# A change to a kernel

A Trainium2 kernel in raw Bass. Each change is traced through the code before it is run; then its result is given, and at the end why.

## The inputs

From the reference program:

~~~python
D_MODEL = 1024
BATCH = 1
SEQ = 1024
DEPTH = 1
DEC_BATCH = 8
DEC_SEQ = 1
PAST_LEN = 512
PAGE_SIZE = 128
BR_WIDTH = 512
N_BRANCH = 4
DN_HEADS = 4
DN_DK = 128
DN_DV = 128
DN_QKV = 2 * DN_HEADS * DN_DK + DN_HEADS * DN_DV
DN_CHUNK = 64
CONV_W = 4
LRU_WIDTH = 512
LRU_BLOCKS = 8
LRU_BW = LRU_WIDTH // LRU_BLOCKS
LRU_C = 8.0
FOX_HEADS = 4
FOX_HD = 128
Q_BLOCK = 128
FOX_F_BIAS = 3.0
MEM_TOKENS = 256
MEM_HEADS = 4
MEM_HD = 128
EPS = 1e-6
F32 = jnp.float32
IN_SIZES = (
    DN_QKV, DN_HEADS * DN_DV, DN_HEADS, DN_HEADS,
    LRU_WIDTH, LRU_WIDTH,
    FOX_HEADS * FOX_HD, FOX_HEADS * FOX_HD, FOX_HEADS * FOX_HD, FOX_HEADS, FOX_HEADS * FOX_HD,
    MEM_HEADS * MEM_HD, MEM_HEADS * MEM_HD,
    N_BRANCH * D_MODEL)
IN_OFFSETS = tuple(int(o) for o in np.cumsum(IN_SIZES)[:-1])
N_IN = int(sum(IN_SIZES))
FOX_F_OFF = int(sum(IN_SIZES[:9]))
kernel_name = 'hybrid_gdn_rglru_fox_mem_step'
~~~

The reference program's inputs, by name, type and shape:

~~~text
x_prompt: float32 [1, 1024, 1024]
x_sample: float32 [8, 1, 1024]
cache_fox_k: float32 [1, 40, 128, 4, 128]
cache_fox_v: float32 [1, 40, 128, 4, 128]
cache_fox_logf: float32 [1, 40, 128, 4]
cache_mem_k: float32 [1, 8, 256, 4, 128]
cache_mem_v: float32 [1, 8, 256, 4, 128]
state_dn: float32 [1, 8, 4, 128, 128]
state_dn_conv: float32 [1, 8, 3, 1536]
state_lru_h: float32 [1, 8, 512]
state_lru_conv: float32 [1, 8, 3, 512]
page_table: int32 [8, 4]
mem_prompt: float32 [1, 256, 1024]
norm_w: float32 [1, 1024]
w_in: float32 [1, 1024, 10252]
b_in: float32 [1, 10252]
dn_conv_w: float32 [1, 4, 1536]
dn_A_log: float32 [1, 4]
dn_dt_bias: float32 [1, 4]
dn_onorm_w: float32 [1, 128]
lru_conv_w: float32 [1, 4, 512]
lru_conv_b: float32 [1, 512]
lru_w_r: float32 [1, 8, 64, 64]
lru_b_r: float32 [1, 512]
lru_w_i: float32 [1, 8, 64, 64]
lru_b_i: float32 [1, 512]
lru_lambda: float32 [1, 512]
fox_qn_w: float32 [1, 128]
fox_kn_w: float32 [1, 128]
mem_norm_w: float32 [1, 1024]
w_mem_kv: float32 [1, 1024, 1024]
mem_qn_w: float32 [1, 128]
mem_kn_w: float32 [1, 128]
w_branch: float32 [1, 4, 512, 1024]
w_out: float32 [1, 1024, 1024]
~~~

## The kernel

This version passes the check below. Parts that the changes do not touch are left out, as marked.

~~~python
from contextlib import ExitStack
import concourse.bass as bass
from concourse import mybir
F32 = mybir.dt.float32
F32R = mybir.dt.float32r
I32 = mybir.dt.int32
I8 = mybir.dt.int8
ALU = mybir.AluOpType
ACT = mybir.ActivationFunctionType
AX = mybir.AxisListType
P = 128
D = 1024
KD = D // P
SEQ = 1024
# ... lines 15 to 21 left out
CH = 128
NCH = SEQ // CH
# ... lines 24 to 88 left out
class Kernel:
    def __init__(self, nc, ins, outs, ctx):
# ... lines 91 to 106 left out
        self.ps = ctx.enter_context(nc.psum_tensor("ps", [P, 8, 512], F32))
# ... lines 108 to 115 left out
        self.at_load = self.at_hi = self.at_lo = 0
# ... lines 117 to 147 left out
    def loads(self, sp, upto):
        for t in range(self.at_load, min(upto, len(self.tiles))):
            src, nk, _ = self.tiles[t]
            if t >= 2:
                sp.wait_ge(self.w_lo, t - 1)
            sp.dma_start(self.raw[:, t % 2, 0:nk], src).then_inc(self.w_loaded[t % 2], 16)
            self.at_load = t + 1
# ... lines 155 to 191 left out
def setup(K):
    nc, i = K.nc, K.i
    with ExitStack() as c:
# ... lines 195 to 224 left out
        with nc.Block(no_gpsimd_drain=True) as block:
            @block.sync
            def _(sp):
# ... lines 228 to 232 left out
                K.loads(sp, 2)
# ... lines 234 to 284 left out
                        K.hL[:, k, 0:SEQ].rearrange("p (a b) -> p a b", a=2), K.ps[:, q:q + 2, :], w,
                        K.hH[:, k, 0:SEQ].bitcast(F32).rearrange("p (a b) -> p a b", a=2), ALU.mult, ALU.subtract)
                    dve.scalar_tensor_tensor(K.hL[:, k, SEQ:TOK], K.ps[:, q + 2, 0:NB], w,
                                             K.hH[:, k, SEQ:TOK].bitcast(F32), ALU.mult,
                                             ALU.subtract).then_inc(lo, 1)
            @block.tensor
            def _(pe):
                pe.wait_ge(made, 3)
                pe.wait_ge(par_in, 16 * len(par_dmas))
                pe.transpose(K.ps[:, 6, 0:NBROW], BR[:], K.ident[0:NBROW, 0:NBROW])
                pe.transpose(K.ps[:, 6, 128:128 + NPROW], PR[:], K.ident[0:NPROW, 0:NPROW])
                for t in range(12):
                    pe.transpose(K.ps[:, 7, 24 * t:24 * t + 24], ST[:, t * P:(t + 1) * P], K.ident[0:24, 0:24])
                for t in range(4):
                    last = pe.transpose(K.ps[:, 7, 288 + 32 * t:320 + 32 * t], SL[:, t * P:(t + 1) * P],
                                        K.ident[0:32, 0:32])
                last.then_inc(tabT, 1)
                pe.wait_ge(scaled, 9)
                for k in range(KD):
                    q = 3 * (k % 2)
                    if k >= 2:
                        pe.wait_ge(lo, k - 1)
                    for t in range(TT8):
                        pe.transpose(K.ps[:, q + t // 4, (t % 4) * P:(t % 4 + 1) * P], X[:, t, k * P:(k + 1) * P],
                                     K.ident[:])
                    pe.transpose(K.ps[:, q + 2, 0:NB], X[0:NB, TT8, k * P:(k + 1) * P],
                                 K.ident[0:NB, 0:NB]).then_inc(xT, 1)
class SmallColumns:
    DNA, FF, DNB = 0, 32, 64
    M = 96
    def __init__(self, K, sb):
        M = self.M
        self.K = K
        self.W, self.WH, self.WL = sb("sw", [P, KD, M]), sb("swH", [P, KD, M], F32R), sb("swL", [P, KD, M], F32R)
        self.col = sb("sw_cols", [M, 8])
        self.Z, self.SP = sb("sz", [M, TOK]), sb("ssp", [M, TOK])
        self.T1, self.U, self.S, self.S2 = (K.merged[0:M, H + x] for x in range(4))
        self.SC, self.MK = sb("s_scan", [M, SEQ]), sb("s_mask", [M, SEQ])
        self.EX = sb("s_exp", [M, NB])
        self.VT = sb("s_value_rows", [P, TT8 + 1, M])
        self.N = {x: K.sem("small_" + x) for x in
                  ("loaded", "prep", "split", "done", "z", "t1", "u", "val", "beta", "tr", "moved", "out",
                   "rows_out")}
    def pool(self, pool):
        W, col, MK, prep = self.W, self.col, self.MK, self.N["prep"]
        pool.memset(W[:], 0.0)
        pool.memset(col[:], 0.0)
        pool.memset(MK[:], 1.0).then_inc(prep, 1)
        pool.wait_ge(prep, 1)
        pool.memset(MK[0:32].rearrange("p (a b) -> p a b", b=CH)[:, :, 0:1], 0.0)
        pool.memset(col[0:32, 3:4], 1.0)
        pool.memset(col[32:64, 3:4], -1.0)
        pool.memset(col[64:96, 3:4], -1.0).then_inc(prep, 1)
        pool.wait_ge(prep, 2)
    def sync_loads(self, sp):
        i, col, loaded = self.K.i, self.col, self.N["loaded"]
        sp.wait_ge(self.N["prep"], 2)
        for name, r in (("dn_a", self.DNA), ("ff", self.FF), ("dn_b", self.DNB)):
            a = OFF[name]
            sp.dma_start(self.W[:, :, r:r + 4], i["w_in"][0, :, a:a + 4].rearrange("(k p) c -> p k c", p=P)
                         ).then_inc(loaded, 16)
            sp.dma_start(col[r:r + 4, 0:1], i["b_in"][0, a:a + 4].rearrange("(c a) -> c a", a=1)
                         ).then_inc(loaded, 16)
        sp.dma_start(col[0:4, 1:2], i["dn_dt_bias"][0].rearrange("(c a) -> c a", a=1)).then_inc(loaded, 16)
        sp.dma_start(col[0:4, 2:3], i["dn_A_log"][0].rearrange("(c a) -> c a", a=1)).then_inc(loaded, 16)
    def sync_stores(self, sp):
        K, VT, SC, EX, rows_out = self.K, self.VT, self.SC, self.EX, self.N["rows_out"]
        DNA, FF, DNB = self.DNA, self.FF, self.DNB
        sp.wait_ge(self.N["out"], 1)
        for t in range(TT8):
            K.store(sp, K.o["fox_logf"][0, 0, t * P:(t + 1) * P], VT[:, t, FF:FF + 4])
        K.store(sp, K.o["fox_logf_s"][0, :, 0], VT[0:NB, TT8, FF:FF + 4])
        sp.dma_start(K.d_rows[0], SC[DNA:DNA + 4]).then_inc(rows_out, 16)
        sp.dma_start(K.d_rows[1], SC[FF:FF + 4]).then_inc(rows_out, 16)
        sp.dma_start(K.d_rows[2], SC[DNB:DNB + 4]).then_inc(rows_out, 16)
        sp.dma_start(K.d_ab[0], EX[DNA:DNA + 4]).then_inc(rows_out, 16)
        sp.dma_start(K.d_ab[1], EX[DNB:DNB + 4]).then_inc(rows_out, 16)
        sp.dma_start(K.d_lf, VT[0:NB, TT8, FF:FF + 4]).then_inc(rows_out, 16)
        sp.wait_ge(rows_out, 96)
        sp.dma_start(K.alpha[:].rearrange("p a h b -> p (a h b)"),
# ... lines 365 to 376 stand in the diff
                       scale=col[:, 3:4], bias=col[:, 4:5]).then_inc(N["z"], 1)
        act.wait_ge(N["t1"], 1)
        act.activation(self.U, self.T1, ACT.Exp).then_inc(N["u"], 1)
    def act_beta(self, act):
        N, DNB = self.N, self.DNB
        act.wait_ge(N["val"], 2)
        act.activation(self.SC[DNB:DNB + 32], self.SP[DNB:DNB + 32, 0:SEQ], ACT.Exp)
        act.activation(self.EX[:], self.SP[:, SEQ:TOK], ACT.Exp).then_inc(N["beta"], 1)
    def act_turned(self, act):
        K, N, M, VT = self.K, self.N, self.M, self.VT
        pair = lambda: K.ps[:, 6:8, 0:4 * M].rearrange("p a (b m) -> p a b m", m=M)
        act.wait_ge(N["tr"], 1)
        for t in range(TT8):
            last = act.activation(K.TK[:, t], K.ps[:, 6 + t // 4, (t % 4) * M:(t % 4 + 1) * M].rearrange(
                "p (g m) -> p g m", g=3)[:, :, 0:H], ACT.Identity)
        last.then_inc(N["moved"], 1)
        act.wait_ge(N["tr"], 2)
        act.activation(VT[:, 0:TT8].rearrange("p (a b) m -> p a b m", a=2), pair(), ACT.Identity
                       ).then_inc(N["moved"], 1)
        act.wait_ge(N["tr"], 3)
        act.activation(VT[0:NB, TT8], K.ps[0:NB, 6, 0:M], ACT.Identity).then_inc(N["out"], 1)
    def dve(self, dve):
        N, col, Z, T1, SP, SC = self.N, self.col, self.Z, self.T1, self.SP, self.SC
        v = self.K.V(dve)
        dve.wait_ge(N["split"], 1)
        dve.tensor_tensor(self.WL[:], self.W[:], self.WH[:].bitcast(F32), ALU.subtract).then_inc(N["split"], 1)
        v.do(dve.scalar_tensor_tensor(col[:, 4:5], col[:, 0:1], col[:, 3:4], col[:, 1:2], ALU.mult, ALU.add))
        dve.tensor_scalar(col[:, 5:6], col[:, 5:6], -1.0, None, ALU.mult).then_inc(N["split"], 1)
        dve.wait_ge(N["split"], 3)
        dve.wait_ge(N["z"], 1)
        v.do(dve.tensor_scalar(T1, Z[:], -1.0, None, ALU.mult))
        dve.tensor_tensor(T1, T1, Z[:], ALU.min).then_inc(N["t1"], 1)
        dve.wait_ge(N["u"], 1)
        log1p_exp(v, Z[:], self.U, self.S, self.S2, SP[:])
        dve.tensor_scalar(SP[:], SP[:], col[:, 5:6], None, ALU.mult).then_inc(N["val"], 1)
        dve.wait_ge(N["val"], 1)
        dve.tensor_tensor_scan(SC[:], self.MK[:], SP[:, 0:SEQ], 0.0, ALU.mult, ALU.add).then_inc(N["val"], 1)
    def pe_logits(self, pe):
        K, N = self.K, self.N
        pe.wait_ge(N["split"], 2)
        for k in range(KD):
            for n, (w, x) in enumerate(((self.WH, K.hH), (self.WH, K.hL), (self.WL, K.hH))):
                for g in range(3):
                    last = pe.matmul(K.ps[0:self.M, 3 + g, 0:G3], w[:, k], x[:, k, g * G3:(g + 1) * G3],
                                     start=(k == 0 and n == 0), stop=(k == KD - 1 and n == 2))
        last.then_inc(N["done"], 1)
    def pe_turn(self, pe):
        K, N, M = self.K, self.N, self.M
        pe.wait_ge(N["beta"], 1)
        for x, SRC in enumerate((self.SC, self.SP)):
            if x:
                pe.wait_ge(N["moved"], x)
            for t in range(TT8):
                last = pe.transpose(K.ps[:, 6 + t // 4, (t % 4) * M:(t % 4 + 1) * M], SRC[:, t * P:(t + 1) * P],
                                    K.ident[0:M, 0:M])
            last.then_inc(N["tr"], 1)
        pe.wait_ge(N["moved"], 2)
        pe.transpose(K.ps[0:NB, 6, 0:M], self.SP[:, SEQ:TOK], K.ident[0:M, 0:M]).then_inc(N["tr"], 1)
def conv_tiles(K, t0, n, name, state0, par, silu, OUT, tag, prompt_out, sample_out,
               masks=None, squares=0, small=False):
    nc = K.nc
    PAD = CONV - 1
    taps = PROW[name]
    end_lo = t0 + n if masks else t0 + n + 1
    with ExitStack() as c:
        sb = lambda n_, s, d=F32: c.enter_context(nc.sbuf_tensor(tag + n_, s, d))
        XI = sb("_in", [P, 2, PAD + TOK])
        TH = sb("_th", [P, 2, TOK]) if silu else None
        XL = sb("_last", [P, n, PAD + NB])
        XR = sb("_last_rows", [PAD + NB, n * P])
        SQ = sb("_sq", [P, 2, SEQ]) if squares else None
        padded, conv, th, fin = (K.sem(tag + x) for x in ("_padded", "_conv", "_tanh", "_silu"))
        sq, sums = K.sem(tag + "_sq"), K.sem(tag + "_sums")
        last_cols, last_tr, last_ev = (K.sem(tag + x) for x in ("_lastc", "_lastt", "_laste"))
        def tap(j, t):
            return par[:, taps + j * n + t:taps + j * n + t + 1]
        small = SmallColumns(K, lambda n_, s, d=F32: c.enter_context(nc.sbuf_tensor(n_, s, d))) if small else None
        with nc.Block(no_gpsimd_drain=True) as block:
            @block.sync
            def _(sp):
                if small:
                    small.sync_loads(sp)
                    K.loads(sp, t0 + 5)
                    small.sync_stores(sp)
                K.loads(sp, t0 + n if masks else t0 + n + 2)
                sp.wait_ge(last_ev, 1)
                K.store(sp, K.o[prompt_out][0, 0], XR[0:PAD])
                K.store(sp, K.o[sample_out][0, :, 2], XR[PAD:PAD + NB])
                sp.wait_ge(K.stored, K.n_stored)
            @block.gpsimd
            def _(pool):
                if small:
                    small.pool(pool)
                pool.memset(XI[:, :, 0:PAD], 0.0).then_inc(padded, 1)
                if masks:
                    for x in range(15):
                        K.split_lo(pool, min(t0 + 1 + x, t0 + n))
                        masks.part(pool, x)
                K.split_lo(pool, end_lo)
# ... lines 476 to 482 stand in the diff
                        K.split_hi(act, min(t + 2, end_lo))
                        act.wait_ge(K.tile_done, t + 1)
                        if j >= 2:
                            act.wait_ge(conv, j - 1)
# ... lines 487 to 495 stand in the diff
                        if j >= 3:
                            act.wait_ge(fin, j - 2)
                        act.activation(TH[:, (j - 1) % 2], OUT(j - 1), ACT.Tanh).then_inc(th, 1)
                    if 2 <= j < squares + 2:
                        act.wait_ge(fin, j - 1)
                        if j >= 4:
                            act.wait_ge(sums, j - 3)
                        act.activation(SQ[:, j % 2], OUT(j - 2)[:, 0:SEQ], ACT.Square).then_inc(sq, 1)
                act.wait_ge(last_tr, 1)
                act.activation(XR[:].rearrange("p (a b) -> p a b", b=512),
                               K.ps[0:PAD + NB, 0:n // 4, :], ACT.Identity).then_inc(last_ev, 1)
            @block.vector
            def _(dve):
                v = K.V(dve)
                if small:
                    small.dve(dve)
                dve.wait_ge(padded, 1)
                for j in range(n + 1):
                    if j < n:
                        dve.wait_ge(*K.emptied(t0 + j))
                        x, y = XI[:, j % 2], OUT(j)[:, 0:SEQ]
                        xs, ys = XI[:, j % 2, PAD + SEQ:], OUT(j)[:, SEQ:TOK]
                        st = K.convs[:, state0 + j, 0:24].rearrange("p (b j) -> p j b", j=PAD)
                        if silu:
                            v.step(dve.tensor_scalar(y, x[:, PAD:PAD + SEQ], tap(3, j), None, ALU.mult))
                            v.step(dve.tensor_scalar(ys, xs, tap(3, j), None, ALU.mult))
                        else:
                            cb = K.par[:, PROW["lru_conv_b"] + j:PROW["lru_conv_b"] + j + 1]
                            v.step(dve.tensor_scalar(y, x[:, PAD:PAD + SEQ], tap(3, j), cb, ALU.mult, ALU.add))
                            v.step(dve.tensor_scalar(ys, xs, tap(3, j), cb, ALU.mult, ALU.add))
                        v.step(dve.tensor_copy(XL[:, j], x[:, SEQ:SEQ + PAD + NB]))
                        for k in range(PAD):
                            v.wait()
                            v.step(dve.scalar_tensor_tensor(y, x[:, k:k + SEQ], tap(k, j), y, ALU.mult, ALU.add))
                            ins = dve.scalar_tensor_tensor(ys, st[:, k], tap(k, j), ys, ALU.mult, ALU.add)
                            if k == PAD - 1:
                                ins.then_inc(conv, 1)
                            else:
                                v.step(ins)
                    if silu and j >= 1:
                        dve.wait_ge(th, j)
                        dve.scalar_tensor_tensor(OUT(j - 1), TH[:, (j - 1) % 2], 1.0, OUT(j - 1), ALU.add,
                                                 ALU.mult).then_inc(fin, 1)
                if not silu:
# ... lines 540 to 553 stand in the diff
                            x = (j - 3) * TT8 + t
                            last = pe.matmul(K.ps[:, 6, x:x + 1], SQ[:, (j - 1) % 2, t * P:(t + 1) * P], K.ones[:],
                                             start=True, stop=True)
                        last.then_inc(sums, 1)
                pe.wait_ge(conv, n)
                pe.wait_ge(*K.emptied(t0 + n - 1))
                for j in range(n):
                    last = pe.transpose(K.ps[0:PAD + NB, j // 4, (j % 4) * P:(j % 4 + 1) * P], XL[:, j], K.ident[:])
                last.then_inc(last_tr, 1)
CONV_OF = {"dn_conv_w": "dn_qkv", "lru_conv_w": "lru_x"}
class Side:
    def sync_first(self, sp): pass
    def sync_part(self, sp, j): pass
    def sync_last(self, sp): pass
    def sync_stores(self, sp): pass
    def pool_first(self, pool): pass
    def act_first(self, act): pass
    def act_before(self, act, j): pass
    def act_after(self, act, j): pass
    def act_last(self, act): pass
    def dve_first(self, dve): pass
    def dve_part(self, dve, j): pass
    def dve_last(self, dve): pass
    def pe_part(self, pe, j, k): pass
    def pe_last(self, pe): pass
def gate_branch(K, t0, name, G, tag, side=None):
    nc = K.nc
    with ExitStack() as c:
        sb = lambda n_, s, d=F32: c.enter_context(nc.sbuf_tensor(tag + n_, s, d))
        TH = sb("_gth", [P, TOK])
        th, silu = K.sem(tag + "_gth"), K.sem(tag + "_silu")
        with nc.Block(no_gpsimd_drain=True) as block:
            @block.sync
            def _(sp):
                K.loads(sp, t0 + 2)
                if side:
                    side.sync_first(sp)
                for j in range(2):
                    K.loads(sp, t0 + 3 + j)
                    if side:
                        side.sync_part(sp, j)
                if side:
                    side.sync_last(sp)
                K.loads(sp, t0 + 4 + 2)
                if side:
                    side.sync_stores(sp)
                    sp.wait_ge(K.stored, K.n_stored)
            @block.gpsimd
            def _(pool):
                if side:
                    side.pool_first(pool)
                K.split_lo(pool, t0 + 4 + 1)
            @block.scalar
            def _(act):
                if side:
                    side.act_first(act)
                for j in range(4):
                    t = t0 + j
                    K.split_hi(act, t + 2)
                    if side:
                        side.act_before(act, j)
                    act.wait_ge(K.tile_done, t + 1)
                    b = BROW[name] + j
                    act.activation(G[:, j].rearrange("p (a b) -> p a b", a=3), K.psum(t), ACT.Identity,
                                   scale=0.5, bias=K.hbias[:, b:b + 1]).then_inc(K.evac_act, 1)
                    if side:
                        side.act_after(act, j)
                    act.wait_ge(*K.emptied(t))
                    if j >= 1:
                        act.wait_ge(silu, j)
                    act.activation(TH[:], G[:, j], ACT.Tanh).then_inc(th, 1)
                if side:
                    side.act_last(act)
            @block.vector
            def _(dve):
                if side:
                    side.dve_first(dve)
                for j in range(4):
                    if side:
                        side.dve_part(dve, j)
# ... lines 634 to 645 left out
def merge_branch(K, t0, n, G):
    nc = K.nc
    with ExitStack() as c:
# ... lines 649 to 653 left out
        with nc.Block(no_gpsimd_drain=True) as block:
            @block.sync
            def _(sp):
                K.loads(sp, t0 + 16 + 2)
# ... lines 658 to 709 left out
def output(K, t0):
# ... lines 711 to 715 left out
    with ExitStack() as c:
# ... lines 717 to 721 left out
        with nc.Block(no_gpsimd_drain=True) as block:
            @block.sync
            def _(sp):
# ... lines 725 to 733 left out
                K.loads(sp, len(K.tiles))
# ... lines 735 to 848 left out
                dve.tensor_scalar(RN[:, 0:n // 2], RN[:, 0:n // 2], SCALE, None, ALU.mult).then_inc(rn, 1)
                dve.wait_ge(d_sq, 1)
                v.do(dve.tensor_reduce(DS[:], R[:], AX.X, ALU.add))
                v.do(dve.tensor_scalar(DS[:], DS[:], EPS, None, ALU.add))
                rsqrt(v, flat(DS), flat(DR), flat(DM))
                v.do(dve.tensor_scalar(DR[:, 0], DR[:, 0], SCALE, None, ALU.mult))
                for r in range(2):
                    dve.tensor_tensor(R[:, r], heads(K.ps[0:NB, r]), DR[:, r].unsqueeze(2).broadcast_to([NB, H, P]),
                                      ALU.mult).then_inc(d_rows, 1)
                for x in (0, 4, 1, 5, 2):
                    dve.wait_ge(back[x], 16)
                    v.step(dve.tensor_tensor(dst[x], dst[x], BC[:, x], ALU.mult))
            @block.gpsimd
            def _(pool):
                g = K.G(pool)
                for x in (6, 3, 7):
                    pool.wait_ge(back[x], 16)
                    g.step(pool.tensor_tensor(dst[x], dst[x], BC[:, x], ALU.mult))
                g.wait()
            @block.tensor
            def _(pe):
                for r, x in enumerate((K.OT, K.merged)):
                    for h in range(H):
                        last = pe.transpose(K.ps[0:NB, r, h * P:(h + 1) * P], x[:, h, SEQ:TOK], K.ident[:])
                last.then_inc(d_tr, 1)
                pe.wait_ge(rn, 1)
                pe.transpose(K.ps[0:n, 7, 0:P], RN[:], K.ident[:]).then_inc(tr, 1)
            @block.scalar
            def _(act):
                act.wait_ge(d_tr, 1)
                act.activation(R[:].rearrange("b r h d -> b r (h d)"), K.ps[0:NB, 0:2], ACT.Square).then_inc(d_sq, 1)
                act.wait_ge(tr, 1)
                act.activation(ROWS[:], K.ps[0:n, 7, 0:P], ACT.Identity).then_inc(moved, 1)
            @block.sync
            def _(sp):
                sp.wait_ge(moved, 1)
                sp.dma_start(K.d_unit.rearrange("x (t p) -> (x t) p", p=P), ROWS[:]).then_inc(out, 16)
                sp.wait_ge(out, 16)
                for x in (0, 6, 4, 1, 3, 5, 2, 7):
                    sp.dma_start(BC[:, x], K.d_unit[x:x + 1].broadcast_to([P, SEQ])).then_inc(back[x], 16)
                sp.wait_ge(d_rows, 2)
                sp.dma_start(K.d_qk.rearrange("r b h d -> b r h d"), R[:]).then_inc(out, 16)
                sp.wait_ge(out, 32)
def delta_rule(K, masks):
    nc = K.nc
    NPAIR = NCH // 2
    LV = 6
    LO, UP, NEGM, STR = masks.LO, masks.UP, masks.NEGM, masks.STR
    with ExitStack() as c:
        sb = lambda n_, s, d=F32: c.enter_context(nc.sbuf_tensor("d" + n_, s, d))
        slots = lambda n_, n: sb(n_, [P, n, H, P])
        XY = K.borrowed("d_xy", 0, [P, 4, H, P])
        X, Y = [XY[:, q] for q in range(2)], [XY[:, 2 + q] for q in range(2)]
        NU, QKT = K.borrowed("d_nu", 1, [P, 4, H, P]), K.borrowed("d_qkT", 2, [P, 4, H, P])
        QG = slots("_qgT", 4)
        VB, KBG, KD_ = slots("_vb", 2), slots("_kbg", 2), slots("_kdec", 2)
        M1, NWT, DT, W = slots("_m1", 2), slots("_nwT", 2), slots("_dT", 2), slots("_w", 2)
        O, SQ = slots("_o", 2), slots("_osq", 2)
        GC = sb("_gc", [P, 2, H, P])
        KN, U, ST, STG = (sb(n_, [P, H, P]) for n_ in ("_kn", "_u", "_state", "_st_decayed"))
        SC, GE, GL = sb("_sc", [P, 3, NCH, H]), sb("_ge", [P, NCH, H]), sb("_g_end", [P, NCH, H])
        OS, OR, OM = sb("_os", [P, 2, H]), sb("_or", [P, 2, H]), sb("_om", [P, 2, H])
        fl = lambda x: x[:].rearrange("p q h -> p (q h)")
        kT = lambda ch, h: K.merged[:, h, ch * CH:(ch + 1) * CH]
        vT = lambda ch, h: K.merged[:, H + h, ch * CH:(ch + 1) * CH]
        qT = lambda ch: K.OT[:, :, ch * CH:(ch + 1) * CH]
        S = {n_: K.sem("dn_" + n_) for n_ in
             ("rows_in", "sel", "gl", "gld", "sc", "diff", "decay", "w", "unit", "qg", "gram", "nu", "tok", "kn", "vb",
              "kb", "first0", "first1", "firsted", "m1", "m1e", "dxy", "upd", "wT", "wTe", "u", "ue", "o", "ocp", "on",
              "oT", "oTe", "ds", "state", "zero", "fin", "fine", "stg")}
        B = [K.ps[:, b].rearrange("p (h d) -> p h d", h=H) for b in range(8)]
        tokv = lambda ch, r: K.TK[:, ch, r]
        bc = lambda ap: ap.unsqueeze(2).broadcast_to([P, H, P])
        mb = lambda ap: ap.unsqueeze(1).broadcast_to([P, H, P])
        with nc.Block(no_gpsimd_drain=True) as block:
            @block.sync
            def _(sp):
                for ch in range(NCH):
                    if ch >= 1:
                        sp.wait_ge(S["qg"], ch)
# ... lines 929 to 934 stand in the diff
            @block.gpsimd
            def _(pool):
                g = K.G(pool)
                pool.memset(ST[:], 0.0).then_inc(S["zero"], 1)
                def identity(p):
                    if p:
                        pool.wait_ge(S["u"], 2 * p - 1)
                    g.step(pool.tensor_copy(X[0], mb(K.ident[:])))
                    pool.tensor_copy(Y[0], mb(K.ident[:])).then_inc(S["first0"], 1)
                def prepare_gram(ch):
                    q = ch % 2
                    pool.wait_ge(S["rows_in"], 32 * (ch + 1))
                    if ch >= 2:
                        pool.wait_ge(S["nu"], ch - 1)
                    g.do(pool.tensor_tensor(DT[:, q], GC[:, 0], bc(tokv(ch, 0)), ALU.subtract))
                    pool.tensor_tensor(DT[:, q], DT[:, q], mb(NEGM[:]), ALU.add).then_inc(S["diff"], 1)
                    g.do(pool.tensor_tensor(W[:, q], GC[:, 1], mb(STR[:]), ALU.mult))
                    pool.wait_ge(S["decay"], ch + 1)
                    pool.tensor_tensor(W[:, q], W[:, q], DT[:, q], ALU.mult).then_inc(S["w"], 1)
                    pool.wait_ge(S["unit"], ch + 1)
                    if ch >= 4:
                        pool.wait_ge(S["o"], ch - 3)
                    pool.tensor_tensor(QG[:, ch % 4], qT(ch), GC[:, 0], ALU.mult).then_inc(S["qg"], 1)
                def prepare_rows(ch):
                    pool.wait_ge(S["kn"], ch + 1)
                    pool.wait_ge(S["sc"], 2)
                    if ch >= 2:
                        pool.wait_ge(S["ds"], ch - 1)
                    q = ch % 2
                    g.step(pool.tensor_tensor(KBG[:, q], KN[:], bc(SC[:, 0, ch]), ALU.mult))
                    pool.tensor_tensor(KD_[:, q], KN[:], bc(SC[:, 1, ch]), ALU.mult).then_inc(S["kb"], 1)
                prepare_gram(0)
                prepare_gram(1)
                for p in range(NPAIR):
                    identity(p)
                    prepare_rows(2 * p)
                    prepare_rows(2 * p + 1)
                    if p + 1 < NPAIR:
                        prepare_gram(2 * p + 2)
                        prepare_gram(2 * p + 3)
            @block.scalar
            def _(act):
                a = K.A(act)
                def prepare_gram(ch):
                    q = ch % 2
                    act.wait_ge(S["diff"], ch + 1)
                    act.activation(DT[:, q], DT[:, q], ACT.Exp).then_inc(S["decay"], 1)
                    act.activation(GC[:, 0], GC[:, 0], ACT.Exp).then_inc(S["unit"], 1)
                def prepare_rows(ch):
                    act.wait_ge(S["tok"], ch + 1)
                    if ch >= 1:
                        act.wait_ge(S["kb"], ch)
                    act.activation(KN[:], B[6], ACT.Identity).then_inc(S["kn"], 1)
                def output(ch):
                    act.wait_ge(S["oT"], ch + 1)
                    act.activation(qT(ch), B[6 + ch % 2], ACT.Identity,
                                   scale=K.par[:, PROW["dn_onorm_w"]:PROW["dn_onorm_w"] + 1]).then_inc(S["oTe"], 1)
                def identity():
                    a.step(act.activation(X[1], mb(K.ident[:]), ACT.Identity))
                    act.activation(Y[1], mb(K.ident[:]), ACT.Identity).then_inc(S["first1"], 1)
                identity()
                act.wait_ge(S["gl"], 1)
                act.activation(GL[:].rearrange("p c h -> p (c h)"), K.ps[:, 7, 0:NCH * H], ACT.Identity
                               ).then_inc(S["gld"], 1)
                act.wait_ge(S["gld"], 1)
                act.activation(GE[:], GL[:], ACT.Exp).then_inc(S["gld"], 1)
                a.step(act.activation(SC[:, 2], K.TK[:, :, 0], ACT.Exp))
                act.wait_ge(S["sc"], 1)
                act.activation(SC[:, 1], SC[:, 1], ACT.Exp).then_inc(S["gld"], 1)
                prepare_gram(0)
                prepare_gram(1)
                for p in range(NPAIR):
                    c0 = 2 * p
                    for l in range(1, LV + 1):
                        for q in range(2):
                            act.wait_ge(S["m1"], (p * LV + l - 1) * 2 + q + 1)
                            act.activation(M1[:, q], B[q], ACT.Identity).then_inc(S["m1e"], 1)
                        if l == 1:
                            prepare_rows(c0)
                        if l == 2:
# ... lines 1015 to 1036 left out
                output(NCH - 2)
                output(NCH - 1)
# ... lines 1039 to 1041 left out
            def _(dve):
# ... lines 1043 to 1105 left out
                square_sums(NCH - 2)
                square_sums(NCH - 1)
                root()
                norm(NCH - 2)
                norm(NCH - 1)
            @block.tensor
            def _(pe):
# ... lines 1113 to 1144 left out
                pe.matmul(K.ps[:, 7, 0:NCH * H].rearrange("p (c h) -> p c h", h=H), masks.SEL[:], K.TK[:, :, 0],
# ... lines 1146 to 1213 left out
                for ch in (NCH - 2, NCH - 1):
                    output(ch)
                pe.wait_ge(S["state"], NCH)
# ... lines 1217 to 1222 left out
        self.K, self.v = K, None
# ... lines 1224 to 1232 left out
        self.N = {x: K.sem("de_" + x) for x in ("k_used", "new", "o", "oT", "osq", "on", "ob")}
# ... lines 1234 to 1236 left out
        K = self.K
# ... lines 1238 to 1250 left out
        K, SK, UU, T, SD = self.K, self.SK, self.UU, self.T, self.SD
# ... lines 1252 to 1277 left out
        K, N = self.K, self.N
# ... lines 1279 to 1283 left out
        K, N = self.K, self.N
# ... lines 1285 to 1292 left out
        K, N = self.K, self.N
# ... lines 1294 to 1301 left out
        self.K = K
# ... lines 1303 to 1307 left out
        self.N = {x: K.sem("lru_" + x) for x in ("zero", "w_in", "product", "gate", "nla", "a", "th", "u", "root",
                                                 "h", "hT", "hTe", "lam", "lamu")}
# ... lines 1310 to 1313 left out
        K = self.K
# ... lines 1315 to 1320 left out
        K = self.K
# ... lines 1322 to 1327 left out
        K, N = self.K, self.N
# ... lines 1329 to 1337 left out
        K, N = self.K, self.N
# ... lines 1339 to 1346 left out
        K, N = self.K, self.N
# ... lines 1348 to 1355 left out
        N = self.N
# ... lines 1357 to 1360 left out
        K, N = self.K, self.N
# ... lines 1362 to 1367 left out
        SM, N, lam = self.SM, self.N, self.lam
# ... lines 1369 to 1375 left out
        K, N, A, U = self.K, self.N, self.A, self.U
# ... lines 1377 to 1385 left out
        K, N, A, U = self.K, self.N, self.A, self.U
# ... lines 1387 to 1396 left out
        self.K, self.tag = K, tag
# ... lines 1398 to 1409 left out
        K = self.K
# ... lines 1411 to 1422 left out
        K = self.K
# ... lines 1424 to 1430 left out
def project_tiles(K, t0, n, row, DST, tag, x=None, cols=TOK, turns=None, rows=None, stores=(), RQ=None,
# ... lines 1432 to 1436 left out
    with ExitStack() as c:
# ... lines 1438 to 1448 left out
        with nc.Block(no_gpsimd_drain=True) as block:
            @block.sync
            def _(sp):
                K.loads(sp, end + 2 if preload else end)
# ... lines 1453 to 1519 left out
def attend(K, KT, V, RQ, tag, fox):
# ... lines 1521 to 1528 left out
    W = SEQ if fox else MEM
# ... lines 1530 to 1536 left out
    with ExitStack() as c:
# ... lines 1538 to 1542 left out
        if fox:
            C = K.borrowed(tag + "_c_bc", 2, [P, 2, SEQ])
            MK = sb("_mask", [P, P])
        N = {x: K.sem(tag + "_" + x) for x in ("c_in0", "c_in1", "rel", "mask", "s", "lg", "max", "exp", "rs", "pT",
                                               "pTe", "v", "od", "b", "oe")}
# ... lines 1548 to 1570 left out
        with nc.Block(no_gpsimd_drain=True) as block:
            @block.sync
            def _(sp):
# ... lines 1574 to 1629 left out
                K.loads(sp, K.at_load + 2)
# ... lines 1631 to 1946 left out
def build(nc, ins, outs):
    with ExitStack() as ctx:
        K = Kernel(nc, ins, outs, ctx)
        dram = lambda name, shape: nc.dram_tensor(name, shape, F32).ap()
        K.d_rows = dram("rows_g_c_beta", (3, H, SEQ))
        K.d_ab = dram("decode_alpha_beta_rows", (2, H, NB))
        K.d_lf = dram("decode_logf", (NB, H))
        K.d_qk = dram("decode_qk", (2, NB, H, P))
        K.d_unit = dram("unit_factors_q_k", (2 * H, SEQ))
        K.d_q = dram("decode_q", (NB, H, P))
# ... lines 1957 to 1987 left out
        def branch_end(t_gate, name, n, tag, side=None):
            with nc.sbuf_tensor(tag + "_gate", [P, H, TOK], F32) as G:
# ... lines 1990 to 1995 left out
        with ExitStack() as c:
            masks = DeltaMasks(K, lambda n_, s, d=F32: c.enter_context(nc.sbuf_tensor(n_, s, d)))
            conv_tiles(K, at["dn_qkv"], 12, "dn_conv_w", 0, K.hpar, True,
                       lambda j: K.OT[:, j] if j < H else K.merged[:, j - H], "ca", "dn_conv", "dn_conv_s",
                       masks=masks, squares=2 * H, small=True)
# ... lines 2001 to 2009 left out
        with ExitStack() as c:
# ... lines 2011 to 2014 left out
            with nc.sbuf_tensor("fox_vT", [P, H, TOK], F32) as VX, \
                    nc.sbuf_tensor("fox_v_new_rows", [NB, H, P], F32) as VS:
                with nc.sbuf_tensor("fox_k_new_rows", [NB, H, P], F32) as KS:
# ... lines 2018 to 2093 left out
~~~

## The check

Each version is built for the chip and then run in the instruction-level simulator with its race detector on. The run must end, and the outputs must be finite and agree with the reference within bounds. A version can fail by a data race, a semaphore race, a deadlock, NaN or inf, wrong values, a read of memory that it has not written, or a refusal by the build. The simulator fills memory that was never written with NaN and refuses most reads of bytes that still belong to an earlier tile.

## Change 1, to the kernel above

~~~diff
--- before.py
+++ after.py
@@ -365,12 +365,14 @@
                      K.d_ab.rearrange("a h b -> (a h b)").unsqueeze(0).broadcast_to([P, 64])
                      ).then_inc(rows_out, 16)
         sp.wait_ge(rows_out, 112)
-    def act_logits(self, act):
+    def act_split(self, act):
         N, col = self.N, self.col
         a = self.K.A(act)
         act.wait_ge(N["loaded"], 16 * 8)
         a.do(act.activation(self.WH[:], self.W[:], ACT.Identity))
         act.activation(col[:, 5:6], col[:, 2:3], ACT.Exp).then_inc(N["split"], 1)
+    def act_logits(self, act):
+        N, col = self.N, self.col
         act.wait_ge(N["done"], 1)
         act.wait_ge(N["split"], 3)
         act.activation(self.Z[:].rearrange("p (a b) -> p a b", a=3), self.K.ps[0:self.M, 3:6, 0:G3], ACT.Identity,
@@ -476,7 +478,7 @@
             @block.scalar
             def _(act):
                 if small:
-                    small.act_logits(act)
+                    small.act_split(act)
                 for j in range(n + 1):
                     if j < n:
                         t = t0 + j
@@ -487,9 +489,11 @@
                         b = BROW[CONV_OF[name]] + j
                         act.activation(XI[:, j % 2, PAD:].rearrange("p (a b) -> p a b", a=3), K.psum(t), ACT.Identity,
                                        bias=K.bias[:, b:b + 1]).then_inc(K.evac_act, 1)
+                    if small and j == 0:
+                        small.act_logits(act)
                     if small and j == 1:
                         small.act_beta(act)
-                    if small and j == 2:
+                    if small and j == 3:
                         small.act_turned(act)
                     if silu and j >= 1:
                         act.wait_ge(conv, j)
@@ -540,14 +544,14 @@
                     dve.wait_ge(conv, n)
             @block.tensor
             def _(pe):
-                if small:
-                    small.pe_logits(pe)
                 for j in range(n):
                     if small and j == 1:
+                        small.pe_logits(pe)
                         pe.wait_ge(small.N["z"], 1)
                     K.project(pe, t0 + j, K.hH, K.hL)
-                    if small and j == 2:
+                    if small and j == 3:
                         small.pe_turn(pe)
+                        pe.wait_ge(small.N["out"], 1)
                     if 3 <= j < squares + 3:
                         pe.wait_ge(sq, j - 2)
                         for t in range(TT8):
@@ -929,6 +933,8 @@
                     for q, r in ((0, 0), (1, 2)):
                         sp.dma_start(GC[:, q], K.d_rows[r, :, ch * CH:(ch + 1) * CH].unsqueeze(0).broadcast_to(
                             [P, H, CH])).then_inc(S["rows_in"], 16)
+                sp.wait_ge(S["u"], NCH)
+                K.loads(sp, K.at_load + 2)
                 sp.wait_ge(S["fine"], 1)
                 K.store(sp, K.o["dn_state"][0, 0].rearrange("h v k -> v h k"), KN[:])
                 sp.wait_ge(K.stored, K.n_stored)
~~~

### Trace

1. The diff, hunk by hunk.
 - `act_logits` is cut in two. `act_split` keeps the `loaded` wait, WH and col 5. `act_logits` keeps the waits on `done` and `split` 3, then Z, T1 and U.
 - ACT in `conv_tiles`: `act_split` first; `act_logits` after the evacuation of j=0; `act_turned` moves from j=2 to j=3.
 - PE: `pe_logits` (banks 3 to 5) moves from before the loop to j=1, ahead of the `z` wait. `pe_turn` (banks 6, 7) moves to j=3, followed by a new wait on `out`.
 - SP in `delta_rule`: a wait on `S["u"]` 8, then `K.loads(sp, K.at_load + 2)` into `K.raw`.

2. Names after the cut. `act_logits` still uses `N`, `col`, `self.Z`, `self.T1`, `self.U`. `a` is used only by `a.do` in `act_split`, which builds it. No name is lost, and the operands are unchanged in engine and memory.

3. Start of the conv block: can ACT, PE, DVE, Pool and SP circle?
 - Pool raises `prep` to 2; SP issues six loads in the loop and two after it, 8×16 = 128, which meets `16 * 8`.
 - ACT makes WH and col 5 (`split` 1). DVE makes WL (2) and col 5 negated (3), then waits on `z`.
 - ACT goes on to `split_hi` up to tile 2. Tiles 0 and 1 were requested by `K.loads(sp, 2)` in `setup`. Pool split tile 0 in `setup`, and splits tile 1 at x=1.
 - PE projects tile 0 and raises `tile_done`; ACT evacuates it and enters `act_logits`, waiting on `done`.
 - PE at j=1 runs `pe_logits`, whose `split` 2 is met, and raises `done`. ACT writes Z and raises `z`. DVE raises `t1`; ACT raises `u`; DVE reaches `val` 2.
 No wait here points backward. DVE enters its tile loop only after this, and no PE or ACT step up to `act_logits` needs `conv`.

4. Do banks 3 to 5 collide with a projection? `psum` is in left-out lines. The old order put the logits in banks 3 to 5 and waited on `z` before project j=1 only, letting project j=0 run while ACT still read 3:6. That protocol needs tile 0 outside banks 3 to 5, and `setup` uses the same alternation, `q = 3 * (k % 2)`. So tile 0 is in banks 0 to 2 and tile 1 in 3 to 5. Now the logits are written after tile 0's matmuls, in other banks, while ACT may be evacuating 0 to 2. Tile 1 comes after `z`, which completes with ACT's read of 3:6. Each group in a bank opens with its own `start`, and the Trainium skill's PSUM page states that the clear covers just that bank, so tile 0's sums are untouched.

5. Are T1, U, S, S2 overwritten by conv outputs? They are `K.merged[:, 4..7]`. `OUT(j)` for j=4..11 is `merged[:, j-4]`, so they are `OUT(8)` to `OUT(11)`, written by DVE itself much later. DVE has passed `small.dve` by then, and its `u` wait covers ACT's write of U.

6. j=1 and j=2. ACT at j=1 evacuates tile 1, then `act_beta` waits on `val` 2, which DVE reaches without ACT beyond `u`. `beta` is raised. ACT waits on `conv` 1, and writes tanh 0. At j=2 it evacuates tile 2 after `conv` 1, waits on `conv` 2, writes tanh 1, waits on `fin` 1, writes `SQ[0]`, `sq` 1. DVE supplies conv 1, 2 and fin 1 in loop order. PE at j=2 now only projects.

7. j=3: does the new `out` wait hang PE? PE projects tile 3 first, so `tile_done` 4 is raised and ACT evacuates tile 3 after `conv` 2. PE waits on `beta` (met), transposes SC into banks 6, 7, `tr` 1. ACT enters `act_turned`, copies TK, `moved` 1; PE transposes SP, `tr` 2; ACT copies VT, `moved` 2; PE writes the sample columns into bank 6, `tr` 3; ACT copies, `out` 1. PE passes. Then `sq` 1 is already met from ACT's j=2, and sums 0..7 go to bank 6. ACT's last read of bank 6 ended before `out`, so the matmul neither collides nor overwrites live data. This order matters, because `sq` 1 no longer follows `act_turned`; the new wait carries that order. At j=4 ACT waits on `sums` 1, which PE raises at its j=3.

8. Does SP starve the tiles while it waits on `out`? `K.loads(sp, t0 + 5)` covers tiles 0 to 4; tile 4 waits on `w_lo` 3, tiles 0 to 2 split. ACT at j=3 asks `split_hi` up to 5, that is tile 4, already issued. Tile 5 is first needed by ACT at j=4, after ACT has raised `out`. SP then stores and loads on. The margin moved by one tile and five tiles still cover it. Pool may stall on tile 5, but `act_turned` and `pe_turn` need nothing from Pool beyond tile 4.

9. `delta_rule` prefetch. Conv loads stop at `t0 + n`, 12 tiles if `dn_qkv` starts the list, so tiles 12 and 13 are added. Their waits are `w_lo` 11 and 12; `end_lo` is `t0 + n` with masks, so both are met before this block. No hang there. `w_loaded` is per slot, one DMA each, and later `K.loads` calls start at `at_load`, so none is issued twice.

10. Is `K.raw` free at that point? `borrowed` is left out. XY takes 4·4·128 floats, the size of two raw slots of 8·128, and index 0 is the likely alias. NU is index 1, QKT index 2, which `o` would read after `u`; `attend` also borrows 2 for C and prefetches inside its block. For XY: Pool's `identity(p)` rewrites `X[0]` and `Y[0]` after `S["u"], 2 * p - 1`, for p=1,2,3 at 1, 3, 5, so `u` counts one per chunk and marks the end of reading for that slot. The total is NCH = 8, the value SP waits for, covering q=0 and q=1 of the last pair. It is reached without SP's later store: SP has already issued all GC loads. The increment sits with PE's work, and the Trainium skill states that matmuls complete in program order, so earlier reads of XY are done.

11. Weighing. No fault followed from any step. The riskiest new access is the raw load over borrowed memory, closed by `sp.wait_ge(S["u"], NCH)` if raw is index 0; next is bank 6 at j=3, closed by `pe.wait_ge(small.N["out"], 1)`. The forecast is that the version should run to the end with right values, the left-out alias map being the remaining doubt.

Verdict before the run: it passes the check (chance of passing: 86 in 100).

### Result

The version passed the check.

## Why change 1 passed

A near version failed with a data race:

~~~text
PsumBankConflict: PSUM bank conflict (core 0): Activation READ(ps) and the earlier PE WRITE(ps) both use PSUM bank 6, partitions 0-31, and nothing orders them: the earlier instruction is PE instruction #475 and engine Activation is only synchronized with PE instructions through #467.
Prior Instruction I-1334 :  PE Matmult out=[dt.float32@ps_set+3079:[[4096, 128], [1, 1]]] in=[dt.float32@ones_set:[[1, 128], [1, 1]], dt.float32@ca_sq_set+896:[[2048, 128], [1, 128]]] start_tensor_calc=True stop_tensor_calc=True tile_size=(128, 128) tile_position=(0, 0)  update:S[ca_sums]++1
[cut]
~~~

From that version to this one:

~~~diff
--- before.py
+++ after.py
@@ -552,4 +552,5 @@
                     if small and j == 3:
                         small.pe_turn(pe)
+                        pe.wait_ge(small.N["out"], 1)
                     if 3 <= j < squares + 3:
                         pe.wait_ge(sq, j - 2)
~~~

The place most easily broken is PSUM bank 6 at PE's j = 3. `pe_turn` ends with a transpose into `K.ps[0:NB, 6, 0:M]`, which ACT copies out in `act_turned` before raising `out`. On the same trip PE then writes square sums to `K.ps[:, 6, x:x + 1]`, gated by `pe.wait_ge(sq, j - 2)`, which is `sq` 1.

Before the change that gate was enough. ACT ran `act_turned` at its j = 2 and raised `sq` 1 later in the same trip. With `act_turned` moved to j = 3, `sq` 1 comes a trip before it and no longer covers the copy. The added `pe.wait_ge(small.N["out"], 1)` takes its place.

The near version differs by that line alone. Its message names a PE write at `ps_set+3079`; 6·512 + 7 = 3079, so bank 6, column 7, the last of the eight matmuls for j = 3, with `update:S[ca_sums]++1`. The Activation read on partitions 0-31 is ordered with PE only through #467, eight instructions before #475. It is likely the copy into `VT[0:NB, TT8]`, which waits for `tr` 3.

The deciding rule is the checker's, in the message: two engines on one bank and partitions need an ordering. The Trainium skill's PSUM page says likewise per bank and quadrant, disjoint columns included.

On a chip. No chip run of this version is shown, and a pass in the simulator leaves that open.

The trace in hindsight. The forecast was right. Step 7 decided it: it saw that "`sq` 1 no longer follows `act_turned`" and that the `out` wait carries the order, which the near version's message bears out. Step 11 put the raw load first and bank 6 second; the near version shows that the second was a live hazard.

Step 4 (`K.psum` giving tile 0 banks 0 to 2), step 9 (`dn_qkv` at the head of the list) and step 10 (`borrowed` index 0 over `raw`, `u` raised with PE's work) rest on left-out lines. The pass shows that no conflict or hang arose from these, but does not confirm the alias map. No run of a version without `sp.wait_ge(S["u"], NCH)` is shown.

To carry over. When a consumer of a PSUM bank moves to a later loop trip, check whether the semaphore gating the bank's next writer is still raised after that consumer's read. If it is now raised a trip earlier and nothing else orders the writer after that read, the writer needs an order such as another wait, on the read's completion or on something that a later compute instruction of its engine raises.
